# A change to a kernel

A Trainium2 kernel in Tile for eight cores. Each change is traced through the code before it is run; then its result is given, and at the end why.

## The inputs

From the reference program:

~~~python
D_MODEL = 2048
BATCH = 1
SEQ = 256
DEPTH = 1
GRID_W = 64
PLE_DIM = 256
D_ATTN = D_MODEL // 2
D_CONV = D_MODEL - D_ATTN
N_HEADS = 8
HEAD_DIM = D_ATTN // N_HEADS
N_CONV_GROUPS = 8
CONV_W = 3
WIN_ROWS_MAX = 8
WIN_COLS = 16
D_FF = 5632
RMS_EPS = 1e-6
D_IN = 3 * D_ATTN + 3 * D_CONV
kernel_name = 'hybrid_natten_shortconv_macaron_block'
_first_inputs = setup_float32
_narrow_inputs = setup_float32
~~~

The reference program's inputs, by name, type and shape, before any split over the cores:

~~~text
x: bfloat16 [1, 256, 2048]
p: bfloat16 [1, 1, 256, 256]
ffn1_norm: bfloat16 [1, 2048]
ffn1_wg: bfloat16 [1, 2048, 5632]
ffn1_wu: bfloat16 [1, 2048, 5632]
ffn1_wd: bfloat16 [1, 5632, 2048]
mix_norm: bfloat16 [1, 2048]
w_in: bfloat16 [1, 2048, 6144]
rpb: bfloat16 [1, 8, 15, 31]
conv_w: bfloat16 [1, 3, 1024]
conv_b: bfloat16 [1, 1024]
attn_out_norm: bfloat16 [1, 1024]
conv_out_norm: bfloat16 [1, 1024]
w_out: bfloat16 [1, 2048, 2048]
ffn2_norm: bfloat16 [1, 2048]
ffn2_wg: bfloat16 [1, 2048, 5632]
ffn2_wu: bfloat16 [1, 2048, 5632]
ffn2_wd: bfloat16 [1, 5632, 2048]
ple_norm: bfloat16 [1, 2048]
ple_w_gate: bfloat16 [1, 2048, 2048]
ple_w_proj: bfloat16 [1, 256, 2048]
final_norm: bfloat16 [2048]
~~~

## The kernel

This version passes the check below.

~~~python
from concourse import mybir, bass
BF = mybir.dt.bfloat16
F32 = mybir.dt.float32
R8 = ("core_a", "core_b", "hbm")
PR = ("core_a", "core_b")
AF = mybir.ActivationFunctionType
OP = mybir.AluOpType
AX = mybir.AxisListType
def input_shard_spec():
    col = (None, None, R8)
    return {
        "x": col, "ffn1_wg": col, "ffn1_wu": col, "ffn1_wd": col,
        "ffn2_wg": col, "ffn2_wu": col, "ffn2_wd": col,
        "ffn1_norm": (None, R8), "mix_norm": (None, R8), "ffn2_norm": (None, R8),
        "ple_norm": (None, R8), "final_norm": (R8,),
        "w_in": (None, None, "hbm"),
        "rpb": (None, PR, None, None), "conv_w": (None, None, PR), "conv_b": (None, PR),
        "attn_out_norm": (None, PR), "conv_out_norm": (None, PR),
        "w_out": col, "ple_w_gate": col, "ple_w_proj": col,
    }
def kernel(tc, ins, outs):
    nc = tc.nc
    pid = nc.sync.partition_id()
    with (
        tc.tile_pool(name="sb", bufs=1) as sb,
        tc.tile_pool(name="wk", bufs=2) as wk,
        tc.tile_pool(name="ps", bufs=1, space=bass.MemoryType.PSUM) as ps,
        tc.tile_pool(name="pm", bufs=2, space=bass.MemoryType.PSUM) as pm,
        tc.tile_pool(name="dr", bufs=1, space=bass.MemoryType.DRAM) as dr,
    ):
        T = lambda shape, dt, name: sb.tile(shape, dt, name=name, tag=name)
        W = lambda shape, dt, name: wk.tile(shape, dt, name=name, tag=name)
        turn = [0]
        def big(i=None, shape=(128, 512), dt=F32):
            if i is None:
                i = turn[0]
                turn[0] = (i + 1) % 6
            return ps.tile(list(shape), dt, name=f"big{i}", tag=f"big{i}")
        sml = lambda: pm.tile([128, 512], F32, name="sml", tag="sml")
        xall = T([128, 2, 256], BF, "xall")
        nc.sync.dma_start(out=xall[:], in_=ins["x"][0].rearrange("(h t) c -> t h c", t=128))
        prx = T([2, 128], BF, "prx")
        zw = T([128, 512], BF, "zw")
        nc.vector.memset(zw[:], 0.0)
        tb = T([128, 1], F32, "tb")
        nc.vector.memset(tb[:], 0.0)
        def table(f):
            nc.scalar.activation(tb[:], tb[:], f)
        def warm(n, cols=512):
            z = sml()
            for _ in range(n):
                nc.tensor.matmul(z[:, 0:cols], lhsT=zw[:, 0:128], rhs=zw[:, 0:cols], start=True, stop=True)
        prm = T([20, 128], BF, "prm")
        nc.vector.memset(prm[:], 0.0)
        two = lambda a: a.rearrange("(a c) -> a c", c=128)
        nc.scalar.dma_start(out=prx[:], in_=two(ins["ffn1_norm"][0]))
        table(AF.Silu)
        gfin = T([128, 256], BF, "gfin")
        pt = T([128, 2, 256], BF, "pt")
        padr = T([14, 128], BF, "padr")
        nc.vector.memset(padr[:], 0.0)
        onesb = T([128, 1], BF, "onesb")
        nc.vector.memset(onesb[:], 1.0)
        onesf = T([128, 128], F32, "onesf")
        nc.vector.memset(onesf[:], 1.0)
        idf = T([128, 128], F32, "idf")
        nc.gpsimd.memset(idf[:], 1.0)
        nc.gpsimd.affine_select(out=idf[:], in_=idf[:], pattern=[[1, 128]], compare_op=OP.is_equal,
                                fill=0.0, base=0, channel_multiplier=-1)
        idb = T([128, 128], BF, "idb")
        nc.vector.tensor_copy(idb[:], idf[:])
        mhalf = T([128, 2], F32, "mhalf")
        nc.vector.memset(mhalf[:], -0.5)
        mtab = T([128, 8, 2], F32, "mtab")
        nc.vector.memset(mtab[:], 0.0)
        mt4 = mtab[:].rearrange("p (a b) c -> p a (b c)", b=2)
        nc.vector.memset(mt4[:, :, 0:1], 1.0)
        nc.vector.memset(mt4[:, :, 3:4], 1.0)
        mk = T([128, 1, 2], F32, "mk")
        hT = [T([128, 8, 129], F32, f"hT{h}") for h in range(2)]
        hF = T([128, 8, 129], F32, "hF")
        sT = [T([128, 8, 256], BF, f"sT{h}") for h in range(2)]
        gT0 = sT[0][:, :, 0:128]
        gT1 = T([128, 8, 65], F32, "gT1")
        win = T([128, 3, 16, 256], BF, "win")
        hidT = [T([128, 8, 768], BF, f"hidT{h}") for h in range(2)]
        bufs = hT + sT + hidT + [hF, gT1]
        hT = [hT] * 4
        wgu = T([128, 16, 1408], BF, "wgu")
        hid = [T([128, 6, 128], BF, f"hid{h}") for h in range(2)]
        ust = [T([128, 6, 128], BF, f"us{h}") for h in range(2)]
        for h in range(2):
            nc.vector.memset(ust[h][64:128, 5, :], 0.0)
        wo = T([128, 16, 256], BF, "wo")
        wpj = T([128, 2, 256], BF, "wpj")
        kp = lambda a: a.rearrange("(k p) c -> p k c", p=128)
        recent = []
        SYNC = mybir.DependencyInfo(mybir.DependencyClass.Sync, mybir.DependencyReason.DATA)
        def ld(out, in_, cap=8, after=None):
            d = nc.sync.dma_start(out=out, in_=in_)
            if after is not None:
                tc.add_manual_dep(d.ins, after.ins.name, SYNC, reason="load window")
            if len(recent) >= cap:
                tc.add_manual_dep(d.ins, recent[-cap].ins.name, SYNC, reason="loads in flight")
            recent.append(d)
        def load_ffn(i, ks, **kw):
            n = f"ffn{i + 1}_"
            for k in ks:
                ld(wgu[:, k:k + 2, 0:704], kp(ins[n + "wg"][0])[:, k:k + 2, :], **kw)
                kw.pop("after", None)
                ld(wgu[:, k:k + 2, 704:1408], kp(ins[n + "wu"][0])[:, k:k + 2, :], **kw)
        def load_wd(i, t, **kw):
            d = ins[f"ffn{i + 1}_wd"][0]
            for R in range(8):
                r0 = R * 704 + t * 384
                n = (3, 2)[t]
                ld(wds[i][:, R, t * 3:t * 3 + n, :], kp(d[r0:r0 + n * 128, :]), **kw)
                kw.pop("after", None)
            if t:
                ld(wds[i][0:64, :, 5, :], d.rearrange("(r h) c -> h r c", h=704)[640:704], **kw)
        def new_wd(i):
            w = T([128, 8, 6, 256], BF, "wd")
            nc.gpsimd.memset(w[64:128, :, 5, :], 0.0)
            wds.append(w)
        wds = []
        wiv = ins["w_in"][0].rearrange("(k p) (s c) -> p k s c", p=128, s=3)
        def load_in(sec, i, **kw):
            k = i * 4
            ld(win[:, sec, k:k + 4, :], wiv[:, k:k + 4, sec, bass.ds((pid // 2) * 256, 256)], **kw)
        def load_out(**kw):
            for k in range(0, 16, 4):
                ld(wo[:, k:k + 4], kp(ins["w_out"][0])[:, k:k + 4], **kw)
        load_ffn(0, (0,))
        pcx = T([128, 2], F32, "pcx")
        hs = [T([128, 256], F32, f"hs{h}") for h in range(2)]
        with tc.collective(replica_groups=[list(range(8))], shared_outs=[b[:] for b in bufs], sems=24) as cc, tc.manual_schedule():
            free = list(cc.sems)
            def gather(dst, src):
                dst = dst[:] if not isinstance(dst, bass.AP) else dst
                sem = free.pop()
                inc = cc.remote_dma_broadcast_einops(dst, src, remote_sem=sem, repeat="R p f -> S p R f")
                cc.wait_inc(sem, inc, acquire=[dst])
            def send_pl(s, hf, g):
                plf = W([128, 129], F32, "pl")
                pl = plf[:, 0:128].bitcast(BF)
                for j in range(2):
                    nc.vector.tensor_scalar(pl[:, j * 128:(j + 1) * 128], hs[hf][:, j * 128:(j + 1) * 128],
                                            col(g + j), None, OP.mult)
                sq = W([128, 256], BF, "sq")
                nc.scalar.activation(sq[:], hs[hf][:], AF.Square)
                def finish():
                    sp = sml()
                    for j in range(2):
                        nc.tensor.matmul(sp[:, 0:1], lhsT=sq[:, j * 128:(j + 1) * 128], rhs=onesb[:], start=j == 0, stop=j == 1)
                    ev = nc.vector.tensor_copy(plf[:, 128:129], sp[:, 0:1])
                    gather(hT[s][hf], plf[:])
                    return ev
                return finish
            def diag(colt):
                dg = W([128, 128], F32, "dg")
                nc.vector.tensor_scalar(dg[:], idf[:], colt, None, OP.mult)
                return dg
            def bcast(dg, name):
                rp = sml()
                nc.tensor.matmul(rp[:, 0:128], lhsT=onesf[:], rhs=dg[:], start=True, stop=True)
                row = T([128, 128], F32, name)
                nc.vector.tensor_copy(row[:], rp[:, 0:128])
                return row
            def rms_col(s, hf):
                ss = W([128, 1], F32, "ss")
                ev = nc.vector.tensor_reduce(ss[:], hT[s][hf][:, :, 128], axis=AX.X, op=OP.add)
                m = W([128, 1], F32, "m")
                nc.vector.tensor_scalar(m[:], ss[:], 1.0 / 2048, 1e-6, OP.mult, OP.add)
                rc = T([128, 1], F32, f"rc{s % 2}{hf}")
                nc.gpsimd.tensor_tensor(out=rc[:], in0=m[:], in1=mhalf[:, 0:1], op=OP.pow)
                return rc, ev
            def hk(s, hf, k):
                return hT[s][hf][:, k // 2, (k % 2) * 64:(k % 2) * 64 + 64].bitcast(BF)
            ORDER = (0, 1, 2, 5, 6, 7, 8, 3, 4, 9, 10)
            POS = {n: (i // 4 if i < 3 else (i + 1) // 4, i % 4 if i < 3 else (i + 1) % 4) for i, n in enumerate(ORDER)}
            def evict_up(U, row, hd, us, part):
                V = [u[:].rearrange("p (n t) -> p n t", n=4) for u in U]
                rb = lambda P, n: row[P].unsqueeze(1).broadcast_to([P.stop - P.start, n, 128])
                A, L, H = slice(0, 128), slice(0, 64), slice(64, 128)
                gs = W([128, 3, 128], BF, "gs")
                sg = W([128, 3, 128], BF, "sg")
                tt = lambda o, x, y: nc.vector.tensor_tensor(out=o, in0=x, in1=y, op=OP.mult)
                if part == 0:
                    tt(gs[:], V[0][:, 0:3], rb(A, 3))
                    nc.scalar.activation(sg[:], gs[:], AF.Silu)
                    tt(us[L, 0:3], V[1][H, 0:3], rb(H, 3))
                    tt(us[H, 0:3], V[1][L, 1:4], rb(L, 3))
                    return tt(hd[:, 0:3], sg[:], us[:, 0:3])
                tt(gs[:, 0:2], V[2][:, 0:2], rb(A, 2))
                tt(gs[:, 2], V[1][:, 0], row[:])
                nc.scalar.activation(sg[:], gs[:], AF.Silu)
                tt(us[L, 3], V[1][H, 3], row[H])
                tt(us[L, 4:6], V[2][H, 2:4], rb(H, 2))
                tt(us[H, 3:5], V[2][L, 2:4], rb(L, 2))
                return tt(hd[:, 3:6], sg[:], us[:, 3:6])
            def up_k(s, hf, U, k, ns):
                x = hk(s, hf, k)
                for n in ns:
                    b, i = POS[n]
                    nc.tensor.matmul(U[b][:, i * 128:(i + 1) * 128], lhsT=wgu[:, k, n * 128:(n + 1) * 128], rhs=x,
                                     start=k == 0 and i == 0, stop=k == 15, skip_group_check=True)
            G1, G2, G3 = ORDER[:3], ORDER[3:7], ORDER[7:]
            def ups(s, sched, hooks={}, done=None):
                U, rows, dgs = [None, None], [None, None], [None, None]
                for n, step in enumerate(sched):
                    if n in hooks:
                        hooks[n]()
                    hf = step[0]
                    if len(step) == 2:
                        ev = evict_up(U[hf], rows[hf], hid[hf], ust[hf], step[1])
                        if done:
                            done(hf, step[1], ev)
                        continue
                    _, k, ns = step
                    if U[hf] is None:
                        U[hf] = [big(hf * 3 + b) for b in range(3)]
                        rc, _ = rms_col(s, hf)
                        dgs[hf] = diag(rc[:])
                    up_k(s, hf, U[hf], k, ns)
                    if k == 5 and rows[hf] is None:
                        rows[hf] = bcast(dgs[hf], f"row{hf}")
            warm(14, 128)
            sxs = []
            for hf in range(2):
                junk = W([128, 256], BF, "junk")
                sx = W([128, 1], F32, "sx")
                nc.scalar.activation(junk[:], xall[:, hf], AF.Square, accum_out=sx[:])
                sxs.append(sx)
            for hf in range(2):
                tp = pm.tile([128, 1024], BF, name="sml", tag="sml")
                plf = W([128, 129], F32, "pl")
                pl = plf[:, 0:128].bitcast(BF)
                for j in range(2):
                    nc.tensor.transpose(tp[:, j * 128:(j + 1) * 128], xall[:, hf, j * 128:(j + 1) * 128], idb[:])
                if hf == 0:
                    tx = big(0, (128, 1024), BF)
                    nc.tensor.transpose(tx[:, 0:2], prx[:], idb[0:2, 0:2])
                    nc.vector.tensor_copy(pcx[:], tx[:, 0:2])
                for j in range(2):
                    nc.vector.tensor_scalar(pl[:, j * 128:(j + 1) * 128], tp[:, j * 128:(j + 1) * 128], pcx[:, j:j + 1], None, OP.mult)
                last = nc.vector.tensor_copy(plf[:, 128:129], sxs[hf][:])
                nc.scalar.activation(hs[hf][:], tp[:, 0:256], AF.Copy)
                gather(hT[0][hf], plf[:])
            warm(40, 128)
            load_ffn(0, (2,), after=last)
            smalls = [
                (padr[0:7, 48:79], ins["rpb"][0, 0, 4:11, :]),
                (padr[7:14, 48:79], ins["rpb"][0, 1, 4:11, :]),
                (prm[2:4, :], two(ins["mix_norm"][0])),
                (prm[4:6, :], two(ins["ffn2_norm"][0])),
                (prm[6:8, :], two(ins["ple_norm"][0])),
                (prm[8:14, :], ins["conv_w"][0].rearrange("w (g c) -> (w g) c", c=128)),
                (prm[14:16, :], two(ins["conv_b"][0])),
                (prm[16:18, :], two(ins["attn_out_norm"][0])),
                (prm[18:20, :], two(ins["conv_out_norm"][0])),
                (mk[:], mtab[:, bass.ds(pid, 1), :]),
            ]
            skew = dr.tile([14, 64, 128], BF, name="skew")
            sk = skew[:].rearrange("(h k) a b -> h k (a b)", h=2)[:, :, 63:63 + 64 * 127].rearrange("h k (c w) -> h c k w", w=127)
            biasb = T([128, 2, 2, 4, 64], BF, "biasb")
            for k in range(4, 16, 2):
                load_ffn(0, (k,))
                for o_, i_ in smalls[:2]:
                    nc.sync.dma_start(out=o_, in_=i_)
                smalls = smalls[2:]
                if k == 8:
                    nc.sync.dma_start(out=skew[:], in_=padr[:].unsqueeze(1).broadcast_to([14, 64, 128]))
            new_wd(0)
            load_wd(0, 0)
            for r in range(4):
                for h in range(2):
                    nc.sync.dma_start(out=biasb[(r % 2) * 64:(r % 2) * 64 + 64, r // 2, h, :, :], in_=sk[h, :, 3 - r:7 - r, 0:64])
            load_wd(0, 1)
            winq = [(sec, i) for sec in (1, 2, 0) for i in range(4)]
            def next_in(n, after=None):
                for _ in range(n):
                    sec, i = winq.pop(0)
                    load_in(sec, i, after=after)
                    after = None
            pcol = T([128, 20], F32, "pcol")
            col = lambda i: pcol[:, i:i + 1]
            wsel = T([128, 2], F32, "wsel")
            bias = T([128, 2, 2, 4, 64], F32, "bias")
            cdg = T([128, 6, 128], BF, "cdg")
            ptT = T([128, 2, 256], BF, "ptT")
            pp = [T([128, 256], F32, f"pp{h}") for h in range(2)]
            def params():
                t0 = pm.tile([128, 1024], BF, name="sml", tag="sml")
                nc.tensor.transpose(t0[:, 0:20], prm[:], idb[0:20, 0:20])
                nc.vector.tensor_copy(pcol[:], t0[:, 0:20])
                wa = W([128, 2], F32, "wa")
                nc.vector.tensor_scalar(wa[:], pcol[:, 16:18], mk[:, 0, 0:1], None, OP.mult)
                nc.vector.scalar_tensor_tensor(out=wsel[:], in0=pcol[:, 18:20], scalar=mk[:, 0, 1:2], in1=wa[:],
                                               op0=OP.mult, op1=OP.add)
                for j in range(6):
                    nc.vector.tensor_scalar(cdg[:, j], idb[:], col(8 + j), None, OP.mult)
            def masks():
                nc.vector.tensor_scalar(bias[:], biasb[:], 128.0 ** 0.5, None, OP.mult)
                for b in range(2):
                    P = slice(b * 64, b * 64 + 64)
                    lo = bias[P].rearrange("p f h k w -> p (f h k) w")
                    nc.gpsimd.affine_select(out=lo[:, :, 0:48], in_=lo[:, :, 0:48], pattern=[[0, 16], [1, 48]],
                                            compare_op=OP.is_ge, fill=-1e30, base=8, channel_multiplier=-1)
                    nc.gpsimd.affine_select(out=lo[:, :, 16:64], in_=lo[:, :, 16:64], pattern=[[0, 16], [-1, 48]],
                                            compare_op=OP.is_ge, fill=-1e30, base=7 - 16, channel_multiplier=1)
            def down2(i, hf, hooks={}):
                O = big(hf * 3)
                w = wds[i]
                n = 0
                for part in range(2):
                    for R in range(8):
                        for t in range(part * 3, part * 3 + 3):
                            if n in hooks:
                                hooks[n]()
                            for j in range(2):
                                nc.tensor.matmul(O[:, j * 128:(j + 1) * 128], lhsT=w[:, R, t, j * 128:(j + 1) * 128],
                                                 rhs=hidT[hf][:, R, t * 128:(t + 1) * 128], start=n == 0 and j == 0,
                                                 stop=n == 47, skip_group_check=True)
                            n += 1
                nc.vector.scalar_tensor_tensor(out=hs[hf][:], in0=O[:, 0:256], scalar=0.5, in1=hs[hf][:], op0=OP.mult, op1=OP.add)
                fin[hf] = send_pl(2 * i + 1, hf, (2, 6)[i])
            def hid_send(i):
                def send(hf, part, ev):
                    c = slice(part * 384, part * 384 + 384)
                    gather(hidT[hf][:, :, c], hid[hf][:, part * 3:part * 3 + 3, :].rearrange("p t c -> p (t c)"))
                    if (i, hf, part) in sent:
                        sent[i, hf, part](ev)
                return send
            sent = {}
            fin = [None, None]
            def ple_proj():
                for hf in range(2):
                    tp = pm.tile([128, 1024], BF, name="sml", tag="sml")
                    for kk in range(2):
                        nc.tensor.transpose(tp[:, kk * 128:(kk + 1) * 128], pt[:, hf, kk * 128:(kk + 1) * 128], idb[:])
                    nc.vector.tensor_copy(ptT[:, :, hf * 128:(hf + 1) * 128], tp[:, 0:256].rearrange("p (a t) -> p a t", a=2))
                for hf in range(2):
                    q_ = sml()
                    for kk in range(2):
                        nc.tensor.matmul(q_[:, 0:256], lhsT=ptT[:, kk, hf * 128:(hf + 1) * 128], rhs=wpj[:, kk, :], start=kk == 0, stop=kk == 1)
                    nc.scalar.activation(pp[hf][:], q_[:, 0:256], AF.Copy, scale=0.5)
            sched = [(0, 0, ORDER), (0, 1, ORDER)]
            for k in range(9):
                sched += [(1, k, ORDER)] + ([(0, k + 2, ORDER)] if k + 2 < 9 else [])
            sched += [(0, k, ORDER) for k in range(9, 16)] + [(0, 0), (0, 1)]
            sched += [(1, k, G1 + G2) for k in range(9, 16)] + [(1, 0)]
            sched += [(1, k, G3) for k in range(9, 16)] + [(1, 1)]
            sent[0, 1, 0] = lambda ev: next_in(3, ev)
            sent[0, 1, 1] = lambda ev: next_in(3, ev)
            ups(0, sched, {24: params}, done=hid_send(0))
            table(AF.Exp)
            masks()
            down2(0, 0)
            down2(0, 1, {10: lambda: next_in(6, fin[0]())})
            s = 1
            X = [T([128, 2, 256], BF, f"X{i}") for i in range(3)]
            vv = [T([128, 2, 128], BF, f"vv{h}") for h in range(2)]
            gc = T([128, 2, 258], BF, "gc")
            nc.vector.memset(gc[:, :, 0:1], 0.0)
            nc.vector.memset(gc[:, :, 257:258], 0.0)
            PO = {}
            rcs, rws, dgs = [None, None], [None, None], [None, None]
            v2 = lambda t: t[:, 0:256].rearrange("p (j t) -> p j t", j=2)
            hcol = lambda hf: slice(hf * 128, hf * 128 + 128)
            def proj(hf, sec, mid={}):
                PO[hf, sec] = big()
                O = v2(PO[hf, sec])
                for k in range(16):
                    if k in mid:
                        mid[k]()
                    for j in range(2):
                        nc.tensor.matmul(O[:, j], lhsT=win[:, sec, k, j * 128:(j + 1) * 128], rhs=hk(s, hf, k),
                                         start=k == 0 and j == 0, stop=k == 15, skip_group_check=True)
            def evp(hf, sec):
                nc.vector.tensor_tensor(out=X[sec][:, :, hcol(hf)], in0=v2(PO[hf, sec]),
                                        in1=rws[hf][:].unsqueeze(1).broadcast_to([128, 2, 128]), op=OP.mult)
            def v_tok(hf):
                tp = pm.tile([128, 1024], BF, name="sml", tag="sml")
                for j in range(2):
                    nc.tensor.transpose(tp[:, j * 128:(j + 1) * 128], X[2][:, j, hcol(hf)], idb[:])
                nc.scalar.activation(vv[hf][:], v2(tp), AF.Copy)
            def gate_c(hf):
                o = 1 + hf * 128
                nc.vector.tensor_tensor(out=gc[:, :, o:o + 128], in0=X[1][:, :, hcol(hf)], in1=X[2][:, :, hcol(hf)], op=OP.mult)
            A_ = [dict() for _ in range(2)]
            def scores(hf):
                S = big()
                sc = W([128, 2, 256], F32, "sc")
                mx = W([128, 2], F32, "mx")
                pe = W([128, 2, 256], BF, "pe")
                sm = W([128, 2], F32, "sm")
                for j in range(2):
                    Sj = S[:, j * 256:(j + 1) * 256]
                    nc.tensor.matmul(Sj, lhsT=X[0][:, j, hcol(hf)], rhs=X[1][:, j, :], start=j == 0, stop=True, skip_group_check=True)
                for j in range(2):
                    Sj = S[:, j * 256:(j + 1) * 256]
                    nc.vector.tensor_tensor_reduce(out=sc[:, j], in0=Sj, in1=bias[:, hf, j].rearrange("p k w -> p (k w)"),
                                                   scale=-(128.0 ** -0.5), scalar=3e38, op0=OP.add, op1=OP.min, accum_out=mx[:, j:j + 1])
                    nc.scalar.activation(pe[:, j], sc[:, j], AF.Exp, bias=mx[:, j:j + 1], scale=-1.0, accum_out=sm[:, j:j + 1])
                A_[hf].update(pe=pe, sm=sm)
            def probs_t(hf):
                pe = A_[hf]["pe"]
                tp = pm.tile([128, 1024], BF, name="sml", tag="sml")
                for j in range(2):
                    for kk in range(2):
                        nc.tensor.transpose(tp[:, (j * 2 + kk) * 128:(j * 2 + kk + 1) * 128], pe[:, j, kk * 128:(kk + 1) * 128], idb[:])
                pT = W([128, 512], BF, "pT")
                nc.vector.tensor_copy(pT[:], tp[:, 0:512])
                s2 = W([128, 2], F32, "s2")
                sm = A_[hf]["sm"]
                nc.vector.scalar_tensor_tensor(out=s2[:], in0=sm[:], scalar=1e-6, in1=sm[:], op0=OP.mult, op1=OP.mult)
                A_[hf].update(pT=pT, s2=s2)
            def pv(hf):
                O = big()
                for j in range(2):
                    for kk in range(2):
                        nc.tensor.matmul(O[:, j * 128:(j + 1) * 128], lhsT=A_[hf]["pT"][:, (j * 2 + kk) * 128:(j * 2 + kk + 1) * 128],
                                         rhs=vv[kk][:, j], start=j == 0 and kk == 0, stop=kk == 1, skip_group_check=True)
                oj = W([128, 2, 128], BF, "oj")
                so = W([128, 2], F32, "so")
                for j in range(2):
                    nc.scalar.activation(oj[:, j], O[:, j * 128:(j + 1) * 128], AF.Square, accum_out=so[:, j:j + 1])
                A_[hf].update(so=so, O=O)
            def pv_norm(hf):
                s3 = W([128, 2], F32, "s3")
                nc.vector.scalar_tensor_tensor(out=s3[:], in0=A_[hf]["so"][:], scalar=1.0 / 128, in1=A_[hf]["s2"][:], op0=OP.mult, op1=OP.add)
                ro = W([128, 2], F32, "ro")
                nc.gpsimd.tensor_tensor(out=ro[:], in0=s3[:], in1=mhalf[:], op=OP.pow)
                A_[hf].update(ro=ro)
            def attn_norm(hf):
                ao = W([128, 2, 128], BF, "ao")
                for j in range(2):
                    nc.vector.tensor_scalar(ao[:, j], A_[hf]["O"][:, j * 128:(j + 1) * 128], A_[hf]["ro"][:, j:j + 1], mk[:, 0, 0:1],
                                            OP.mult, OP.mult)
                A_[hf].update(ao=ao)
            def conv_mm(hf):
                o = hf * 128
                P = big()
                for g in range(2):
                    for j in range(3):
                        nc.tensor.matmul(P[:, g * 128:(g + 1) * 128], lhsT=cdg[:, j * 2 + g], rhs=gc[:, g, o + j:o + j + 128],
                                         start=g == 0 and j == 0, stop=j == 2, skip_group_check=True)
                A_[hf].update(P=P)
            def conv_gate(hf):
                y = T([128, 2, 128], F32, f"y{hf}")
                for g in range(2):
                    nc.vector.scalar_tensor_tensor(out=y[:, g], in0=A_[hf]["P"][:, g * 128:(g + 1) * 128], scalar=col(14 + g),
                                                   in1=X[0][:, g, hcol(hf)], op0=OP.add, op1=OP.mult)
                ysq = W([128, 2, 128], BF, "ysq")
                nc.scalar.activation(ysq[:], y[:], AF.Square)
                A_[hf].update(y=y, ysq=ysq)
            def conv_norm(hf):
                sp = sml()
                for g in range(2):
                    nc.tensor.matmul(sp[:, g:g + 1], lhsT=A_[hf]["ysq"][:, g], rhs=onesb[:], start=g == 0, stop=True, skip_group_check=True)
                m = W([128, 2], F32, "mc")
                nc.vector.tensor_scalar(m[:], sp[:, 0:2], 1.0 / 128, 1e-6, OP.mult, OP.add)
                rc = W([128, 2], F32, "rcc")
                nc.gpsimd.tensor_tensor(out=rc[:], in0=m[:], in1=mhalf[:], op=OP.pow)
                A_[hf].update(rcc=rc)
            def conv_diag(hf):
                dg = W([128, 2, 128], F32, "dgc")
                for g in range(2):
                    nc.vector.tensor_scalar(dg[:, g], idf[:], A_[hf]["rcc"][:, g:g + 1], mk[:, 0, 1:2], OP.mult, OP.mult)
                A_[hf].update(dg=dg)
            def conv_out(hf):
                rp = sml()
                nc.tensor.matmul(rp[:, 0:256], lhsT=onesf[:], rhs=A_[hf]["dg"][:].rearrange("p g t -> p (g t)"), start=True, stop=True)
                ct = W([128, 2, 128], BF, "ct")
                nc.vector.tensor_tensor(out=ct[:], in0=A_[hf]["y"][:], in1=v2(rp), op=OP.mult)
                A_[hf].update(ct=ct)
            def mix_send(hf):
                tq = sml()
                nc.tensor.matmul(tq[:, 0:256], lhsT=idb[:], rhs=A_[hf]["ct"][:].rearrange("p g t -> p (g t)"), start=True, stop=False,
                                 skip_group_check=True)
                for j in range(2):
                    nc.tensor.matmul(tq[:, j * 128:(j + 1) * 128], lhsT=A_[hf]["ao"][:, j], rhs=idb[:], start=False, stop=True,
                                     skip_group_check=True)
                at = W([128, 2, 128], BF, "at")
                ev = nc.vector.tensor_tensor(out=at[:], in0=v2(tq), in1=wsel[:].unsqueeze(2).broadcast_to([128, 2, 128]), op=OP.mult)
                gather(sT[hf], at[:].rearrange("p j t -> p (j t)"))
                return ev
            def start_half(hf):
                rcs[hf], ev = rms_col(s, hf)
                dgs[hf] = diag(rcs[hf][:])
                return ev
            def row_of(hf):
                rws[hf] = bcast(dgs[hf], f"row{hf}")
            O2 = [None, None]
            def wout(hf):
                O2[hf] = big()
                n = 0
                for R in range(8):
                    for i in range(2):
                        kb = R + i if R % 2 == 0 else 7 + R + i
                        for j in range(2):
                            nc.tensor.matmul(O2[hf][:, j * 128:(j + 1) * 128], lhsT=wo[:, kb, j * 128:(j + 1) * 128],
                                             rhs=sT[hf][:, R, i * 128:(i + 1) * 128], start=n == 0,
                                             stop=n >= 30, skip_group_check=True)
                            n += 1
            def res2(hf):
                nc.vector.tensor_tensor(out=hs[hf][:], in0=hs[hf][:], in1=O2[hf][:, 0:256], op=OP.add)
                fin[hf] = send_pl(2, hf, 4)
            def late():
                ev = fin[1]()
                load_out(after=ev)
                load_ffn(1, (0, 2))
            start_half(0)
            proj(0, 1, {6: late, 10: lambda: row_of(0)})
            evp(0, 1)
            proj(0, 2)
            evp(0, 2)
            proj(0, 0, {8: lambda: v_tok(0)})
            gate_c(0)
            evp(0, 0)
            start_half(1)
            proj(1, 1, {8: lambda: row_of(1)})
            evp(1, 1)
            proj(1, 2, {6: lambda: scores(0)})
            evp(1, 2)
            gate_c(1)
            def mid_a():
                conv_mm(0)
                probs_t(0)
                conv_gate(0)
            def mid_b():
                pv(0)
                pv_norm(0)
                conv_norm(0)
            proj(1, 0, {5: lambda: v_tok(1), 7: mid_a, 13: mid_b})
            evp(1, 0)
            attn_norm(0)
            conv_mm(1)
            scores(1)
            conv_diag(0)
            conv_out(0)
            conv_gate(1)
            ev = mix_send(0)
            load_ffn(1, (4, 6), after=ev)
            probs_t(1)
            conv_norm(1)
            pv(1)
            conv_diag(1)
            pv_norm(1)
            conv_out(1)
            attn_norm(1)
            ev = mix_send(1)
            load_ffn(1, (8,), after=ev)
            table(AF.Silu)
            lates = [
                (gfin[:], ins["final_norm"][:].partition_broadcast(128)),
                (pt[:], ins["p"][0, 0].rearrange("(h t) c -> t h c", t=128)),
                (wpj[:], kp(ins["ple_w_proj"][0])),
            ]
            new_wd(1)
            wout(0)
            res2(0)
            warm(8, 128)
            fin[0]()
            wout(1)
            res2(1)
            warm(8, 128)
            ev = fin[1]()
            load_ffn(1, range(10, 16, 2), after=ev)
            load_wd(1, 0, cap=4)
            load_wd(1, 1, cap=4)
            for o_, i_ in lates:
                ld(o_, i_, cap=4)
            wgt = T([128, 16, 256], BF, "wo")
            def load_gate(ev):
                for k in range(0, 16, 8):
                    ld(wgt[:, k:k + 8], kp(ins["ple_w_gate"][0])[:, k:k + 8], after=ev)
            sent[1, 1, 1] = load_gate
            lag = 5
            sched = [(0, k, ORDER) for k in range(lag)]
            for k in range(16):
                sched += [(1, k, G2)] + ([(0, k + lag, ORDER)] if k + lag < 16 else [])
                if k + lag == 15:
                    sched += [(0, 0), (0, 1)]
            sched += [(1, k, G1) for k in range(16)] + [(1, 0)]
            sched += [(1, k, G3) for k in range(16)] + [(1, 1)]
            ups(2, sched, done=hid_send(1))
            down2(1, 0)
            down2(1, 1, {10: lambda: fin[0](), 12: ple_proj})
            G, H, rh = [None, None], [None, None], [None, None]
            def gate_scale(hf):
                rc, _ = rms_col(3, hf)
                rh[hf] = T([128, 1], F32, f"rh{hf}")
                nc.vector.tensor_scalar(rh[hf][:], rc[:], 0.5, None, OP.mult)
            def gate_mm(hf, ks):
                if ks[0] == 0:
                    G[hf] = [big(0 if hf == 0 else 2), None]
                for k in ks:
                    nc.tensor.matmul(G[0][0][:, 0:256], lhsT=hk(3, 0, k), rhs=wgt[:, k, :], start=k == 0, stop=k == 15)
            def gate_mm_b(j):
                G[1][j] = big(3 + j)
                for k in range(16):
                    nc.tensor.matmul(G[1][j][:, 0:128], lhsT=hk(3, 1, k), rhs=wgt[:, k, j * 128:(j + 1) * 128], start=k == 0, stop=k == 15)
            def h_tok(hf):
                H[hf] = big(1 if hf == 0 else 2)
                for j in range(2):
                    nc.tensor.transpose(H[hf][:, j * 128:(j + 1) * 128], hs[hf][:, j * 128:(j + 1) * 128], idf[:])
            def gate_ev(hf, src, c0, n, pl, acc):
                c = slice(c0, c0 + n)
                g = T([128, n], F32, f"g{hf}{c0}")
                nc.scalar.activation(g[:], src, AF.Tanh, scale=rh[hf][:, 0:1])
                nc.vector.scalar_tensor_tensor(out=g[:], in0=g[:], scalar=1.0, in1=pp[hf][:, c], op0=OP.add, op1=OP.mult)
                h4 = T([128, n], F32, f"h4{hf}{c0}")
                nc.vector.tensor_tensor(out=h4[:], in0=g[:], in1=H[hf][:, c], op=OP.add)
                junk = W([128, 256], BF, "junk")
                nc.scalar.activation(junk[:, 0:n], h4[:], AF.Square, accum_out=acc)
                nc.vector.tensor_tensor(out=pl, in0=h4[:], in1=gfin[:, c], op=OP.mult)
            def store(ot, hf, q_):
                nc.sync.dma_start(out=outs[0][0][hf * 128:(hf + 1) * 128, q_ * 1024:(q_ + 1) * 1024],
                                  in_=ot[:, q_ * 4:q_ * 4 + 4].rearrange("p r c -> p (r c)"))
            h_tok(0)
            gate_scale(0)
            gate_mm(0, range(0, 10))
            fin[1]()
            gate_mm(0, range(10, 16))
            plA = W([128, 129], F32, "pl")
            gate_ev(0, G[0][0][:, 0:256], 0, 256, plA[:, 0:128].bitcast(BF), plA[:, 128:129])
            gather(hF, plA[:])
            h_tok(1)
            warm(16, 256)
            gate_scale(1)
            G[1] = [None, None]
            sqc = T([128, 1], F32, "sqc")
            plB0 = T([128, 128], BF, "plB0")
            plB1 = T([128, 65], F32, "plB1")
            gate_mm_b(0)
            gate_mm_b(1)
            gate_ev(1, G[1][0][:, 0:128], 0, 128, plB0[:], sqc[:])
            gather(gT0, plB0[:])
            gate_ev(1, G[1][1][:, 0:128], 128, 128, plB1[:, 0:64].bitcast(BF), plB1[:, 64:65])
            nc.vector.tensor_tensor(out=plB1[:, 64:65], in0=plB1[:, 64:65], in1=sqc[:], op=OP.add)
            gather(gT1, plB1[:])
            def final_col(ss_src):
                ss = W([128, 1], F32, "ss")
                nc.vector.tensor_reduce(ss[:], ss_src, axis=AX.X, op=OP.add)
                m = W([128, 1], F32, "m")
                nc.vector.tensor_scalar(m[:], ss[:], 1.0 / 2048, 1e-6, OP.mult, OP.add)
                rc = W([128, 1], F32, "rcf")
                nc.gpsimd.tensor_tensor(out=rc[:], in0=m[:], in1=mhalf[:, 0:1], op=OP.pow)
                return rc
            rc = final_col(hF[:, :, 128])
            ots = T([128, 3, 16, 256], BF, "win")
            ot = ots[:, 0, 0:8, :]
            src = hF[:, :, 0:128].bitcast(BF)
            nc.vector.tensor_scalar(ot[:, 0:4], src[:, 0:4], rc[:, 0:1], None, OP.mult)
            store(ot, 0, 0)
            nc.vector.tensor_scalar(ot[:, 4:8], src[:, 4:8], rc[:, 0:1], None, OP.mult)
            store(ot, 0, 1)
            rc = final_col(gT1[:, :, 64])
            ot = ots[:, 1, 0:8, :]
            s0, s1 = gT0, gT1[:, :, 0:64].bitcast(BF)
            nc.scalar.activation(ot[:, 4:8, 128:256], s1[:, 4:8], AF.Copy, scale=rc[:, 0:1])
            nc.vector.tensor_scalar(ot[:, 0:4, 0:128], s0[:, 0:4], rc[:, 0:1], None, OP.mult)
            nc.vector.tensor_scalar(ot[:, 0:4, 128:256], s1[:, 0:4], rc[:, 0:1], None, OP.mult)
            store(ot, 1, 0)
            nc.vector.tensor_scalar(ot[:, 4:8, 0:128], s0[:, 4:8], rc[:, 0:1], None, OP.mult)
            store(ot, 1, 1)
~~~

## The check

Each version is built for the chip and then run in the instruction-level simulator with its race detector on. The run must end, and the outputs must be finite and agree with the reference within bounds. A version can fail by a data race, a semaphore race, a deadlock, NaN or inf, wrong values, a read of memory that it has not written, or a refusal by the build. The simulator fills memory that was never written with NaN and refuses most reads of bytes that still belong to an earlier tile. Tile gives a tile its slot at its first write; tiles of one tag take their slots in the order in which the code first writes them, while other ready work may be reordered; a deadlock over slots is found when the kernel is built.

## Change 1, to the kernel above

~~~diff
--- before.py
+++ after.py
@@ -268,14 +268,14 @@
                 for o_, i_ in smalls[:2]:
                     nc.sync.dma_start(out=o_, in_=i_)
                 smalls = smalls[2:]
-                if k == 8:
-                    nc.sync.dma_start(out=skew[:], in_=padr[:].unsqueeze(1).broadcast_to([14, 64, 128]))
             new_wd(0)
             load_wd(0, 0)
-            for r in range(4):
-                for h in range(2):
-                    nc.sync.dma_start(out=biasb[(r % 2) * 64:(r % 2) * 64 + 64, r // 2, h, :, :], in_=sk[h, :, 3 - r:7 - r, 0:64])
             load_wd(0, 1)
+            def load_bias(ev):
+                ld(skew[:], padr[:].unsqueeze(1).broadcast_to([14, 64, 128]), after=ev)
+                for r in range(4):
+                    for h in range(2):
+                        nc.sync.dma_start(out=biasb[(r % 2) * 64:(r % 2) * 64 + 64, r // 2, h, :, :], in_=sk[h, :, 3 - r:7 - r, 0:64])
             winq = [(sec, i) for sec in (1, 2, 0) for i in range(4)]
             def next_in(n, after=None):
                 for _ in range(n):
@@ -287,6 +287,8 @@
             wsel = T([128, 2], F32, "wsel")
             bias = T([128, 2, 2, 4, 64], F32, "bias")
             cdg = T([128, 6, 128], BF, "cdg")
+            idA = T([128, 128], BF, "idA")
+            idC = T([128, 128], BF, "idC")
             ptT = T([128, 2, 256], BF, "ptT")
             pp = [T([128, 256], F32, f"pp{h}") for h in range(2)]
             def params():
@@ -297,6 +299,8 @@
                 nc.vector.tensor_scalar(wa[:], pcol[:, 16:18], mk[:, 0, 0:1], None, OP.mult)
                 nc.vector.scalar_tensor_tensor(out=wsel[:], in0=pcol[:, 18:20], scalar=mk[:, 0, 1:2], in1=wa[:],
                                                op0=OP.mult, op1=OP.add)
+                nc.vector.tensor_scalar(idA[:], idb[:], mk[:, 0, 0:1], None, OP.mult)
+                nc.vector.tensor_scalar(idC[:], idb[:], mk[:, 0, 1:2], None, OP.mult)
                 for j in range(6):
                     nc.vector.tensor_scalar(cdg[:, j], idb[:], col(8 + j), None, OP.mult)
             def masks():
@@ -350,7 +354,7 @@
             sched += [(0, k, ORDER) for k in range(9, 16)] + [(0, 0), (0, 1)]
             sched += [(1, k, G1 + G2) for k in range(9, 16)] + [(1, 0)]
             sched += [(1, k, G3) for k in range(9, 16)] + [(1, 1)]
-            sent[0, 1, 0] = lambda ev: next_in(3, ev)
+            sent[0, 1, 0] = load_bias
             sent[0, 1, 1] = lambda ev: next_in(3, ev)
             ups(0, sched, {24: params}, done=hid_send(0))
             table(AF.Exp)
@@ -380,9 +384,10 @@
                 nc.vector.tensor_tensor(out=X[sec][:, :, hcol(hf)], in0=v2(PO[hf, sec]),
                                         in1=rws[hf][:].unsqueeze(1).broadcast_to([128, 2, 128]), op=OP.mult)
             def v_tok(hf):
-                tp = pm.tile([128, 1024], BF, name="sml", tag="sml")
-                for j in range(2):
-                    nc.tensor.transpose(tp[:, j * 128:(j + 1) * 128], X[2][:, j, hcol(hf)], idb[:])
+                tp = sml()
+                for j in range(2):
+                    nc.tensor.matmul(tp[:, j * 128:(j + 1) * 128], lhsT=X[2][:, j, hcol(hf)], rhs=idA[:], start=j == 0, stop=True,
+                                     skip_group_check=True)
                 nc.scalar.activation(vv[hf][:], v2(tp), AF.Copy)
             def gate_c(hf):
                 o = 1 + hf * 128
@@ -432,12 +437,6 @@
                 ro = W([128, 2], F32, "ro")
                 nc.gpsimd.tensor_tensor(out=ro[:], in0=s3[:], in1=mhalf[:], op=OP.pow)
                 A_[hf].update(ro=ro)
-            def attn_norm(hf):
-                ao = W([128, 2, 128], BF, "ao")
-                for j in range(2):
-                    nc.vector.tensor_scalar(ao[:, j], A_[hf]["O"][:, j * 128:(j + 1) * 128], A_[hf]["ro"][:, j:j + 1], mk[:, 0, 0:1],
-                                            OP.mult, OP.mult)
-                A_[hf].update(ao=ao)
             def conv_mm(hf):
                 o = hf * 128
                 P = big()
@@ -447,7 +446,7 @@
                                          start=g == 0 and j == 0, stop=j == 2, skip_group_check=True)
                 A_[hf].update(P=P)
             def conv_gate(hf):
-                y = T([128, 2, 128], F32, f"y{hf}")
+                y = W([128, 2, 128], BF, "y")
                 for g in range(2):
                     nc.vector.scalar_tensor_tensor(out=y[:, g], in0=A_[hf]["P"][:, g * 128:(g + 1) * 128], scalar=col(14 + g),
                                                    in1=X[0][:, g, hcol(hf)], op0=OP.add, op1=OP.mult)
@@ -457,29 +456,30 @@
             def conv_norm(hf):
                 sp = sml()
                 for g in range(2):
-                    nc.tensor.matmul(sp[:, g:g + 1], lhsT=A_[hf]["ysq"][:, g], rhs=onesb[:], start=g == 0, stop=True, skip_group_check=True)
+                    nc.tensor.matmul(sp[:, 256 + g:257 + g], lhsT=A_[hf]["ysq"][:, g], rhs=onesb[:], start=g == 0, stop=True, skip_group_check=True)
+                for g in range(2):
+                    nc.tensor.matmul(sp[:, g * 128:(g + 1) * 128], lhsT=A_[hf]["y"][:, g], rhs=idC[:], start=False, stop=True,
+                                     skip_group_check=True)
                 m = W([128, 2], F32, "mc")
-                nc.vector.tensor_scalar(m[:], sp[:, 0:2], 1.0 / 128, 1e-6, OP.mult, OP.add)
+                nc.vector.tensor_scalar(m[:], sp[:, 256:258], 1.0 / 128, 1e-6, OP.mult, OP.add)
                 rc = W([128, 2], F32, "rcc")
                 nc.gpsimd.tensor_tensor(out=rc[:], in0=m[:], in1=mhalf[:], op=OP.pow)
-                A_[hf].update(rcc=rc)
-            def conv_diag(hf):
-                dg = W([128, 2, 128], F32, "dgc")
+                A_[hf].update(rcc=rc, sp=sp)
+            def conv_scale(hf):
+                ct = W([128, 2, 128], BF, "ct")
                 for g in range(2):
-                    nc.vector.tensor_scalar(dg[:, g], idf[:], A_[hf]["rcc"][:, g:g + 1], mk[:, 0, 1:2], OP.mult, OP.mult)
-                A_[hf].update(dg=dg)
-            def conv_out(hf):
-                rp = sml()
-                nc.tensor.matmul(rp[:, 0:256], lhsT=onesf[:], rhs=A_[hf]["dg"][:].rearrange("p g t -> p (g t)"), start=True, stop=True)
-                ct = W([128, 2, 128], BF, "ct")
-                nc.vector.tensor_tensor(out=ct[:], in0=A_[hf]["y"][:], in1=v2(rp), op=OP.mult)
+                    nc.scalar.activation(ct[:, g], A_[hf]["sp"][:, g * 128:(g + 1) * 128], AF.Copy, scale=A_[hf]["rcc"][:, g:g + 1])
                 A_[hf].update(ct=ct)
+            def mix_join(hf):
+                ao = W([128, 2, 128], BF, "ao")
+                for j in range(2):
+                    nc.vector.scalar_tensor_tensor(out=ao[:, j], in0=A_[hf]["O"][:, j * 128:(j + 1) * 128], scalar=A_[hf]["ro"][:, j:j + 1],
+                                                   in1=A_[hf]["ct"][:, j], op0=OP.mult, op1=OP.add)
+                A_[hf].update(ao=ao)
             def mix_send(hf):
                 tq = sml()
-                nc.tensor.matmul(tq[:, 0:256], lhsT=idb[:], rhs=A_[hf]["ct"][:].rearrange("p g t -> p (g t)"), start=True, stop=False,
-                                 skip_group_check=True)
-                for j in range(2):
-                    nc.tensor.matmul(tq[:, j * 128:(j + 1) * 128], lhsT=A_[hf]["ao"][:, j], rhs=idb[:], start=False, stop=True,
+                for j in range(2):
+                    nc.tensor.matmul(tq[:, j * 128:(j + 1) * 128], lhsT=A_[hf]["ao"][:, j], rhs=idb[:], start=j == 0, stop=True,
                                      skip_group_check=True)
                 at = W([128, 2, 128], BF, "at")
                 ev = nc.vector.tensor_tensor(out=at[:], in0=v2(tq), in1=wsel[:].unsqueeze(2).broadcast_to([128, 2, 128]), op=OP.mult)
@@ -509,46 +509,44 @@
             def late():
                 ev = fin[1]()
                 load_out(after=ev)
-                load_ffn(1, (0, 2))
+                load_ffn(1, (0, 2, 4))
             start_half(0)
             proj(0, 1, {6: late, 10: lambda: row_of(0)})
             evp(0, 1)
             proj(0, 2)
             evp(0, 2)
-            proj(0, 0, {8: lambda: v_tok(0)})
+            start_half(1)
             gate_c(0)
+            proj(1, 1, {0: lambda: v_tok(0), 8: lambda: row_of(1)})
+            evp(1, 1)
+            proj(0, 0)
             evp(0, 0)
-            start_half(1)
-            proj(1, 1, {8: lambda: row_of(1)})
-            evp(1, 1)
             proj(1, 2, {6: lambda: scores(0)})
             evp(1, 2)
             gate_c(1)
             def mid_a():
+                probs_t(0)
                 conv_mm(0)
-                probs_t(0)
                 conv_gate(0)
             def mid_b():
                 pv(0)
                 pv_norm(0)
                 conv_norm(0)
-            proj(1, 0, {5: lambda: v_tok(1), 7: mid_a, 13: mid_b})
+            proj(1, 0, {3: lambda: v_tok(1), 5: mid_a, 12: mid_b})
             evp(1, 0)
-            attn_norm(0)
             conv_mm(1)
             scores(1)
-            conv_diag(0)
-            conv_out(0)
+            conv_scale(0)
             conv_gate(1)
+            mix_join(0)
             ev = mix_send(0)
-            load_ffn(1, (4, 6), after=ev)
+            load_ffn(1, (6,), after=ev)
             probs_t(1)
             conv_norm(1)
             pv(1)
-            conv_diag(1)
             pv_norm(1)
-            conv_out(1)
-            attn_norm(1)
+            conv_scale(1)
+            mix_join(1)
             ev = mix_send(1)
             load_ffn(1, (8,), after=ev)
             table(AF.Silu)
~~~

### Trace

1. The hunks, in the order of the diff.
 - Load section: the `skew` DMA at `k == 8` and the eight `biasb` DMAs go, and `load_bias(ev)` defines both (DRAM `skew`, SBUF `biasb`, sync queue).
 - New tiles `idA` and `idC`, [128,128] BF, 256 bytes per partition each.
 - `params` writes `idA` and `idC` from `idb` and `mk`.
 - `sent[0, 1, 0]` becomes `load_bias` in place of `lambda ev: next_in(3, ev)`.
 - `v_tok`: transposes become matmuls against `idA` into an F32 `sml` bank.
 - `attn_norm` is removed.
 - `conv_gate`: `y` becomes a BF tile of pool `wk`, two slots.
 - `conv_norm`: sums move to columns 256 and 257 of `sp`, and `y` times `idC` goes into columns 0 to 255.
 - `conv_diag` and `conv_out` become `conv_scale`. `mix_join` is added and `mix_send` shortened.
 - `late` loads ffn2 k = 0, 2, 4, and the load after the first `mix_send` shrinks to 6. The order of the `proj` calls changes.

2. Bias path. `padr` rows 0 to 13 are loaded in the first trip of `for k in range(4, 16, 2)`. `load_bias` is reached from `done(hf, step[1], ev)` at (0, 1, 0), inside `ups(0, ...)`, and writes `skew`, then reads it through `sk`. Does `masks()` read `biasb` too early? `masks()` is written after `ups`, and the `skew` and `biasb` accesses are tracked tile accesses, so the write, read and mask are ordered. This hunk closes on its own data.

3. The replaced hook also carried weight loads. What did it load? `winq = [(sec, i) for sec in (1, 2, 0) for i in range(4)]` has 12 entries, and `next_in` pops n of them. Only `next_in` calls `load_in`. The earlier calls were `next_in(3, ev)` at (0,1,0), `next_in(3, ev)` at (0,1,1), and `next_in(6, fin[0]())` in `down2(0, 1, ...)`: 3 + 3 + 6 = 12.

4. The calls left are `sent[0, 1, 1] = lambda ev: next_in(3, ev)` and `next_in(6, fin[0]())`, so 3 + 6 = 9.
 - First call: (1,0), (1,1), (1,2).
 - Second call: (1,3), (2,0), (2,1), (2,2), (2,3), (0,0).
 - Left in `winq`: (0,1), (0,2), (0,3).
 `load_in` writes `win[:, sec, k:k + 4, :]` with `k = i * 4`. Section 0 therefore gets k = 0 to 3 only, and `win[:, 0, 4:16, :]` is not loaded by either call.

5. Does another line write those bytes? `load_bias` writes `skew` and `biasb` only. `late` calls `load_out` and `load_ffn`, which write `wo` and `wgu`. No memset touches `win`. The next tile of tag `win` is `ots`, first written at the end. So 12 of the 16 k-blocks of section 0 have no writer.

6. Who reads them? `proj(0, 0)` runs `lhsT=win[:, sec, k, j * 128:(j + 1) * 128]` with sec = 0. Trips k = 0 and 3 read loaded data. Trip k = 4 with j = 0 reads `win[:, 0, 4, 0:128]`, never written, and k = 15 is the same. `proj(1, 0)` repeats it. Sections 1 and 2 are complete, so `proj(0, 1)`, `proj(0, 2)` and `proj(1, 1)` are sound, and `proj(0, 0)` comes before the remaining changed readers. This is independent of scheduling: no write of those bytes exists to be waited for.

7. PSUM in `conv_norm`. The matmul at column 256 has start set. The Trainium skill's PSUM page says such a matmul clears the bits of the whole 2 KiB bank in the quadrants written, leaving the data. Column 257 and columns 0 to 255 follow with start false onto clear bits, each column written once, so they overwrite. Can the second matmul's missing start add stale data? No, since the clear covers the bank. The same holds for `v_tok` and `mix_send`, where only j = 0 sets start. `sp` is F32 and 258 columns fit in 512.

8. Operands and scaling. `conv_scale` has ScalarE read PSUM with an F32 [128,1] scale and write BF to SBUF. `mix_join` has one PSUM tensor input and one SBUF input. `idA` and `idC` are written in `params` (hook 24 of `ups(0)`), before `v_tok`, and `mk` is in the last trip's `smalls`: ten entries, two per trip, gone after five of six trips. On attention cores `mk[:, 0, 1]` is 0, so `idC` is zero and `ct` vanishes when `y` is finite. On conv cores `idA` is zero, and `s2` stays positive through `sm`, so `ro` is finite.

9. Slots. Calls of `big()` in the new order: `proj(0,1)` 0, `proj(0,2)` 1, `proj(1,1)` 2, `proj(0,0)` 3, `proj(1,2)` 4, `scores(0)` 5, `proj(1,0)` 0, `conv_mm(0)` 1, `pv(0)` 2, `conv_mm(1)` 3, `scores(1)` 4, `pv(1)` 5, `wout(0)` 0, `wout(1)` 1. Each earlier holder is evicted by a line written before its reuse. `sp` of half 0 sits in one of two `sml` slots until `conv_scale(0)`. The next `sml` request is `mix_send(0)`, written after it, so no cycle over slots appears.

10. Halves. `scores(0)` reads all of `X[1]`, written by `evp(0, 1)` and `evp(1, 1)` earlier in the code. `conv_mm(0)` needs gc column 129 from `gate_c(1)`, which is written before `mid_a`. `start_half(1)` reads `hT[1][1]`, whose gather is issued by `late` inside `proj(0, 1)`. These close.

11. Weighing. The one fault found is certain on every schedule: nine chunks are loaded where twelve are needed, and the Q/gate projection at k = 4 reads SBUF bytes with no earlier write. The memory there holds the simulator's NaN fill, so NaN in `X[0]` would be the visible consequence, with the unwritten read as the event itself and the earlier one. The forecast is a failure by a read of never-written memory, with NaN the nearest alternative label.

Verdict before the run: it reads memory that it has not written, or goes out of bounds (chance of passing: 2 in 100).

### Result

The version read memory that it had not written, or went out of bounds.

~~~text
concourse.bass_interp.WorkerFailure: Worker process crashed during simulation: 1 (exit code 1), 2 (exit code 1), 3 (exit code 1), 4 (exit code 1), 5 (exit code 1), 6 (exit code 1), 7 (exit code 1), 8 (exit code 1)
Worker 1 raised RuntimeError: Attempt to read data for sbuf tensor win_147 (id: 27) accessed memory that's uninitialized
(The other workers' errors are in this exception's `raised`, and on stderr.)
~~~

## Trying a fix

Steps 3 to 6 found it. `win_147` in the message is the tile of tag `win`, whose section 0 lacks its last three chunks because the replaced hook's `next_in(3, ev)` went. A repair must supply those; the surviving `sent[0, 1, 1]` hook can pop six and leave `load_bias` alone.

~~~diff
--- before.py
+++ after.py
@@ -356,5 +356,5 @@
             sched += [(1, k, G3) for k in range(9, 16)] + [(1, 1)]
             sent[0, 1, 0] = load_bias
-            sent[0, 1, 1] = lambda ev: next_in(3, ev)
+            sent[0, 1, 1] = lambda ev: next_in(6, ev)
             ups(0, sched, {24: params}, done=hid_send(0))
             table(AF.Exp)
~~~

The calls now pop 6 + 6 = 12 entries, so all of `win` is written before the projections, and no pop meets an empty queue. No space is added. The remaining risk is a fault hidden by the early stop: the written bits in `conv_norm`, the bf16 `y`, or the later `biasb` loads. The slots, the PSUM starts and the 16 k-blocks of ffn2 loads all work out on paper. Chance of passing: 87 in 100.

The patched version passed the check.

The run confirms that six pops at `sent[0, 1, 1]` and six in `down2` load all of `win`; it was not run on a chip. The patch cures the fault: the missing weights really arrive. Nothing of the change is given up, though three more chunks now queue behind the (0,1,1) event. Calling `next_in(3, ev)` inside `load_bias`, after its DMAs, would restore the count too. The PSUM and half-order hunks passed together; none was tested alone.

## Why change 1 failed

The rule is that every byte that a matmul multiplies needs an earlier write; it comes from the message and the stated check. Before the change the three hooks popped 3 + 3 + 6 = 12 entries, the length of `winq`, and that count protected the section 0 projections. That the reader is the matmul of `proj(0, 0)` at k = 4 is likely, as the message gives no instruction.

A chip would be harmed too: by the code, the section 0 projection would multiply by whatever those SBUF bytes held, so its result would be wrong. This was not run on a chip.

The trace in hindsight. Steps 3 to 6 decided it and hold: the count 9 against 12, the missing blocks 4 to 15 of section 0, and the reader. In step 8, "the last trip's `smalls`" has to be read as the last trip that still has entries, the fifth, at k = 12; the sixth has none. The conclusion drawn there stands. The result settles the choice in step 11 between an unwritten read and NaN: the read is refused first. The pass of the patched version, which keeps the PSUM, slot and half-order changes of steps 7, 9 and 10, shows that together they pass the check.

To carry over. When a hook that also drains a load queue is replaced by another, recount the pops that remain against the queue's length and name the chunks left without a load.
